# A change to a kernel

A Trainium2 kernel in Tile for eight cores. Each change is traced through the code before it is run; then its result is given, and at the end why.

## The inputs

From the reference program:

~~~python
D_MODEL = 1024
BATCH = 1
SEQ = 512
DEPTH = 1
CTX_LEN = 256
GRID_W = 64
NORM_EPS = 1e-6
A_GROUPS = 8
A_WIDTH = 1024
A_GW = A_WIDTH // A_GROUPS
A_CHUNK = 128
B_HEADS = 8
B_HEAD_DIM = 128
B_WIDTH = B_HEADS * B_HEAD_DIM
B_CHUNK = 64
SHORT_CONV = 3
D_FF = 2816
FFN_CONV = 3
OFF_K = 0
OFF_V = OFF_K + B_WIDTH
OFF_BA = OFF_V + B_WIDTH
OFF_Q = OFF_BA + 4 * B_HEADS
OFF_Z = OFF_Q + B_WIDTH
OFF_U = OFF_Z + B_WIDTH
OFF_AV = OFF_U + A_WIDTH
OFF_GA = OFF_AV + A_WIDTH
OFF_GB = OFF_GA + D_MODEL
IN_COLS = OFF_GB + D_MODEL
STATE_COLS = OFF_Q
kernel_name = 'hybrid_gmlp_gdn_dit_block'
_first_inputs = setup_float32
_narrow_inputs = setup_float32
~~~

The reference program's inputs, by name, type and shape, before any split over the cores:

~~~text
x: bfloat16 [1, 512, 1024]
c: bfloat16 [1, 1024]
ctx: bfloat16 [1, 256, 1024]
c_ctx: bfloat16 [1024]
w_mod: bfloat16 [1, 1024, 6144]
b_mod: bfloat16 [1, 6144]
norm1_g: bfloat16 [1, 1024]
w_in: bfloat16 [1, 1024, 8224]
conv_qkv: bfloat16 [1, 3, 3072]
a_log: bfloat16 [1, 2, 8]
dt_bias: bfloat16 [1, 2, 8]
onorm_g: bfloat16 [1, 128]
w_proj_b: bfloat16 [1, 1024, 1024]
a_ln_g: bfloat16 [1, 1024]
a_ln_b: bfloat16 [1, 1024]
a_ws: bfloat16 [1, 8, 128, 128]
a_bs: bfloat16 [1, 8, 128]
w_proj_a: bfloat16 [1, 1024, 1024]
w_out: bfloat16 [1, 1024, 1024]
norm2_g: bfloat16 [1, 1024]
w_up: bfloat16 [1, 1024, 5632]
ffn_conv_w: bfloat16 [1, 3, 2816]
ffn_conv_b: bfloat16 [1, 2816]
w_down: bfloat16 [1, 2816, 1024]
final_g: bfloat16 [1024]
~~~

## The kernel

This version passes the check below. Parts that the changes do not touch are left out, as marked.

~~~python
import numpy as np
import ml_dtypes
from concourse import mybir
import concourse.bass as bass
BF = mybir.dt.bfloat16
F32 = mybir.dt.float32
I32 = mybir.dt.int32
I16 = mybir.dt.int16
ALU = mybir.AluOpType
AF = mybir.ActivationFunctionType
G8 = [list(range(8))]
EPS = 1e-6
D = 1024
NB = 1056 + 1024
OFF_K, OFF_V, OFF_BA, OFF_Q = 0, 1024, 2048, 2080
OFF_Z, OFF_U, OFF_AV, OFF_GA = 3104, 4128, 5152, 6176
A8 = ("core_a", "core_b", "hbm")
LEVELS = [1, 2, 4, 8, 16, 32, 64]
def input_shard_spec():
    return {
        "x": (None, A8, None),
        "ctx": (None, A8, None),
# ... lines 23 to 38 left out
    def add(name, m):
        nonlocal pos
        cols[name] = (pos, pos + m.shape[1])
        pos += m.shape[1]
        mats.append(m.astype(np.float32))
# ... lines 44 to 58 left out
def kernel(tc, ins, outs):
    nc = tc.nc
    V, S, T, P = nc.vector, nc.scalar, nc.tensor, nc.gpsimd
# ... lines 62 to 66 left out
    ps = es.enter_context(tc.psum_pool(name="ps", bufs=1))
    es1 = ExitStack()
    eb = es1.enter_context(tc.sbuf_pool(name="eb", bufs=1))
    def bank(name, shape, dt=F32, tag="b"):
        return ps.tile(shape, dt, name=name, tag=tag, bufs={"b": 5, "f": 2, "a": 1}[tag])
    cur = [eb]
    def tile(name, shape, dt=BF, pool=None, tag=None):
        return (pool or cur[0]).tile(shape, dt, name=name, **({"tag": tag, "bufs": 1} if tag else {}))
# ... lines 75 to 77 left out
    def C(name):
        a, b = ccol[name]
        return cst[:, a:b]
# ... lines 81 to 88 left out
    def rows(eng, t, r0, ap, n=128):
        k = ap.shape[-1] // n
        eng.dma_start(out=t[r0 : r0 + k, 0:n], in_=ap.rearrange("o (k p) -> (o k) p", p=n))
# ... lines 92 to 103 left out
    dtb = tile("dtb", [128, 2])
    P.dma_start(out=alog[:], in_=ins["a_log"].rearrange("o d h -> o (d h)").broadcast_to([128, 2]))
    P.dma_start(out=dtb[:], in_=ins["dt_bias"].rearrange("o d h -> o (d h)").broadcast_to([128, 2]))
    cvp = tile("cvp", [3, 3, 128])
    P.dma_start(out=cvp[:], in_=ins["conv_qkv"][0].rearrange("t (w c) -> t w c", w=3)[:, :, bass.ds(pid * 128, 128)])
    nc.scalar.dma_start(out=cst[:, 256:], in_=ctab[:, 256:])
    def wslice(name, off, n=128):
        t = tile(name, [128, 8, n], tag=name)
        d = nc.sync.dma_start(out=t[:], in_=w_in[:, bass.ds(pid * n + off, n)].rearrange("(k p) f -> p k f", p=128))
        return t, d
# ... lines 114 to 130 left out
    def ld(eng, out_, in_):
        later.append(eng.dma_start(out=out_, in_=in_))
# ... lines 133 to 137 left out
    lnb = tile("lnb", [128, 128])
    ld(nc.sync, lnb[:], ins["a_ln_b"].broadcast_to([128, 128]))
    ong = tile("ong", [128, 128])
    ld(nc.sync, ong[:], ins["onorm_g"].broadcast_to([128, 128]))
    wm2 = tile("wm2", [128, 8, 512])
    ld(nc.sync, wm2[:], w_mod[:, bass.ds(pid * 512 + 2048, 512)].rearrange("(k p) f -> p k f", p=128))
# ... lines 144 to 151 left out
    def big(name, src, k, n, pool=None):
        t = tile(name, [128, k, n], pool=pool)
        for h in range(0, k, 2):
            later.append(nc.sync.dma_start(out=t[:, h : h + 2, :], in_=src[h * 128 : (h + 2) * 128, :].rearrange("(k p) f -> p k f", p=128)))
        return t
    wpa = big("wpa", ins["w_proj_a"][0], 8, 1024, sb)
    wpb = big("wpb", ins["w_proj_b"][0], 8, 1024, sb)
    wo = big("wo", ins["w_out"][0], 8, 1024, sb)
    xg = tile("xg", [128, 8, 8, 64], pool=sb)
    cg = tile("cg", [128, 8, 8, 32], pool=sb)
# ... lines 162 to 169 left out
    def open_cc(stack, tiles):
        ccx[0] = stack.enter_context(tc.collective(replica_groups=G8, shared_outs=[t[:] for t in tiles], sems=len(tiles)))
        ccx[1] = iter(ccx[0].sems)
    es2 = ExitStack()
    open_cc(es2, allout)
    def gather(dst, src, pat="R p f -> S p R f", rearr=False):
        cc = ccx[0]
        sem = next(ccx[1])
        inc = cc.remote_dma_broadcast_einops(dst, src, remote_sem=sem, **{"rearrange" if rearr else "repeat": pat})
        cc.wait_inc(sem, inc, acquire=[dst])
    def order(i_, j_, cls=mybir.DependencyClass.NoSync):
        tc.add_manual_dep(i_.ins, j_.ins.name, mybir.DependencyInfo(cls, mybir.DependencyReason.DATA), reason="order")
        return i_
    def nosync(i_, j_):
        return order(i_, j_)
    def sync(i_, j_):
        return order(i_, j_, mybir.DependencyClass.Sync)
    def warm(n, after):
        p = bank("warm", [128, 512], F32, "f")
        for _ in range(n):
            after = nosync(T.matmul(p[:], C("id"), cst[:, 0:512], start=True, stop=True), after)
        return after
    def rsqrt(x, shape, name):
        y = tile(name + "_y", shape, F32)
        t = tile(name + "_t", shape, F32)
        V.tensor_scalar(t[:].bitcast(I32), x.bitcast(I32), 1, None, ALU.logical_shift_right)
        V.tensor_scalar(y[:].bitcast(I32), t[:].bitcast(I32), -1, 0x5F3759DF, ALU.mult, ALU.add)
        for _ in range(2):
            V.scalar_tensor_tensor(t[:], x, -0.5, y[:], ALU.mult, ALU.mult)
            V.tensor_tensor(t[:], t[:], y[:], ALU.mult)
            V.scalar_tensor_tensor(y[:], t[:], 1.5, y[:], ALU.add, ALU.mult)
        return y
    pws = {}
    for nm_, e_ in (("m", -0.5), ("p", 0.5)):
        t_ = tile("pw" + nm_, [128, 1], F32, pool=sb)
        V.memset(t_[:], e_)
        pws[e_] = t_
    def power(x, shape, name, e, op0=None, s0=0.0):
        y = tile(name, shape, F32)
        if op0 is not None:
            P.tensor_scalar(y[:], x, s0, None, op0)
            x = y[:]
        return y, P.tensor_tensor(y[:], x, pws[e][0 : shape[0], 0:1].broadcast_to(shape), ALU.pow)
    sqj = tile("sqj", [96, D], tag="sqj")
    ssa = tile("ssa", [96, 2], F32)
    sq_i = S.activation(sqj[:, 0:512], xin[:, 0:512], AF.Square, accum_out=ssa[:, 0:1])
    V.tensor_tensor_reduce(sqj[:, 512:1024], xin[:, 512:1024], xin[:, 512:1024], 1.0, D * EPS, ALU.mult, ALU.add, ssa[:, 1:2])
    Yt = [[tile(f"Y{d}{l}", [128, 6, 128], pool=sb, tag=f"Y{d}{l}") for l in range(6)] for d in range(2)]
# ... lines 218 to 225 left out
    th = tile("cth", [128, 16], F32)
    nosync(S.activation(th[:], pT[:, 0:16], AF.Tanh, scale=0.5), sq_i)
    V.scalar_tensor_tensor(th[:], th[:], 1.0, pT[:, 0:16], ALU.add, ALU.mult)
    cT = tile("cT", [128, 8, 2], pool=sb)
    cT_i = V.tensor_scalar(cT[:].rearrange("p k v -> p v k"), th[:].rearrange("p (v k) -> p v k", v=2), 0.5, None, ALU.mult)
    ssx = tile("ssx", [96, 1], F32)
    ssx_i = nosync(V.tensor_scalar(ssx[:], ssa[:, 0:1], ssa[:, 1:2], 1.0 / D, ALU.add, ALU.mult), cT_i)
    rsx, rsx_i = power(ssx[:], [96, 1], "rsx", -0.5)
    nosync(rsx_i, zero_i)
    xn = tile("xn", [96, D], tag="xn")
    xn_i = V.tensor_scalar(xn[:, 0:512], xin[:, 0:512], rsx[:], None, ALU.mult)
# ... lines 237 to 241 left out
    pnp = bank("pnp", [128, 10], BF)
    nosync(T.transpose(pnp[:], prn[:, :], cst[0:10, 0:10]), m1_i)
    pN = tile("pN", [128, 10], F32)
    nosync(V.tensor_copy(pN[:], pnp[:]), xn_i)
    n1T, b1T = pN[:, 0:8], pN[:, 8:10]
    m1s = tile("m1s", [128, 2, 2], F32)
    V.tensor_tensor(m1s[:], m1p[:], b1T.unsqueeze(2).broadcast_to([128, 2, 2]), ALU.add)
    fl = lambda t: t[:].rearrange("p a b -> p (a b)")
    fl3 = lambda t: t[:].rearrange("p r a b -> p r (a b)")
    gather(m1g[:], fl(m1s))
    cxp = bank("cxp", [128, 8, 32], BF)
    for k in range(8):
# ... lines 254 to 259 left out
    A1 = tile("A1", [128, 8, 2], F32)
    V.scalar_tensor_tensor(A1[:], m1v[:, 8:16, :], 1.0, n1T.unsqueeze(2).broadcast_to([128, 8, 2]), ALU.add, ALU.mult)
    xts = tile("xts", [128, 8, 64])
    cts = tile("cts", [128, 8, 32])
    ctf = tile("ctf", [128, 8, 32], F32)
    bc = lambda ap, n: ap.broadcast_to([128, 8, n])
    V.tensor_tensor(ctf[:], cxp[:], bc(A1[:, :, 1:2], 32), ALU.mult)
    V.tensor_tensor(cts[:], ctf[:], bc(m1v[:, 0:8, 1:2], 32), ALU.add)
    gather(fl3(cg), fl(cts))
    gate = None
    for k in range(8):
# ... lines 271 to 274 left out
        pgate = ins_
    gather(fl3(xg), fl(xts))
    def pg(i_):
        tc.add_manual_dep(i_.ins, pgate.ins.name, mybir.DependencyInfo(mybir.DependencyClass.Sync, mybir.DependencyReason.DATA), reason="keep the queue free")
        return i_
    def tok_mm(outf, h, nt, w, after=None):
        for t in range(nt):
            for k in range(8):
                i_ = T.matmul(outf(t), h[:, k, 128 * t : 128 * t + 128], w[:, k, :], start=k == 0, stop=k == 7)
                if after is not None:
                    order(i_, after)
        return i_
    pe = [None]
    def pe_order(i_):
        if pe[0] is not None:
            order(i_, pe[0])
        pe[0] = i_
        return i_
    def mm(o, l, r, start, stop):
        return pe_order(T.matmul(o, l, r, start=start, stop=stop))
    def tr(o, i_):
        return pe_order(T.transpose(o, i_, C("id")))
    fills = []
    def fill(n):
        for _ in range(min(n, len(fills))):
            fills.pop(0)()
    hx = tile("hx", [128, 8, 512])
    hc = tile("hc", [128, 8, 256])
# ... lines 303 to 307 left out
    for l, d in yz[4:]:
        nosync(zero(l, d), hc_i)
    for k in range(8):
        hx_i = V.tensor_copy(hx[:, k, :].rearrange("p (r f) -> p r f", r=8), xg[:, :, k, :])
    wbs = tile("wbs", [128, 8, 4])
    pg(P.tensor_copy(wbs[:].unsqueeze(3), wba[:].rearrange("p k (c h) -> p k c h", h=8)[:, :, :, bass.ds(pid, 1)]))
    cvtp = bank("cvtp", [128, 3, 4], BF, "f")
    cvT = tile("cvT", [128, 3, 3], F32)
    dg = tile("dg", [128, 9, 128])
    def proj_c(w, h, n, tag):
        st = {}
        def go(k):
            if k == 0:
                st["p"] = bank("pj", [128, n], F32, tag)
            mm(st["p"][:].rearrange("p (r f) -> p r f", r=8), w[:, k, :], h[:, :, k, :], k == 0, k == 7)
            if k == 7:
                st["r"] = eb.tile([128, n], BF, name="cvr", tag=f"cvr{n}", bufs=2)
                st["i"] = S.activation(st["r"][:], st["p"][:], AF.Copy)
        return st, [lambda k=k: go(k) for k in range(8)]
    def conv_c(st, wi, n, dst, tag, after=None):
        s2 = {}
        def go(k):
            r = st["r"]
            if k == 0:
                s2["y"] = bank("cv", [128, n], F32, tag)
            y = s2["y"]
            if k == 0:
                mm(y[:], dg[:, 3 * wi + 1, :], r[:], True, False)
            elif k == 1:
                mm(y[:, 1:n], dg[:, 3 * wi, :], r[:, 0 : n - 1], False, False)
            else:
                mm(y[:, 0 : n - 1], dg[:, 3 * wi + 2, :], r[:, 1:n], False, True)
                u = eb.tile([128, n], BF, name="cvu", tag=f"cvu{n}", bufs=2)
                t_ = s2["t"] = S.activation(u[:], y[:], AF.Tanh, scale=0.5)
                if after is not None:
                    nosync(t_, after[0])
                s2["v"] = V.scalar_tensor_tensor(dst, u[:], 1.0, y[:], ALU.add, ALU.mult)
        return s2, [lambda k=k: go(k) for k in range(3)]
    def run(ts):
        for t_ in ts:
            t_()
    def toks(src, n, nm, tag, evac):
        st = {}
        def go(t):
            if t == 0:
                st["tp"] = bank("tp" + nm, [128, n, 128], BF, tag)
            tr(st["tp"][:, t, :], src[:, t * 128 : (t + 1) * 128])
            if t == n - 1:
                evac(st["tp"])
        return [lambda t=t: go(t) for t in range(n)]
    def proj_tm(w, tag, st):
        def go(t, k):
            if t == 0 and k == 0:
                st["p"] = bank("pt", [128, 4, 128], F32, tag)
            st["i"] = mm(st["p"][:, t, :], hx[:, k, 128 * t : 128 * t + 128], w[:, k, :], k == 0, k == 7)
        return [lambda t=t, k=k: go(t, k) for t in range(4) for k in range(8)]
    def proj_cm(w, j0, tag, done):
        st = {}
        def go(b, k):
            if b == 0 and k == 0:
                st["p"] = bank("pu", [128, 512], F32, tag)
            mm(st["p"][:, 256 * b : 256 * b + 256].rearrange("p (r f) -> p r f", r=4), w[:, k, j0 : j0 + 128], xg[:, 4 * b : 4 * b + 4, k, :], k == 0, k == 7)
            if b == 1 and k == 7:
                done(st["p"])
        return [lambda b=b, k=k: go(b, k) for b in range(2) for k in range(8)]
    kT = tile("kT", [128, 768])
    qT = tile("qT", [128, 512])
    vT = tile("vT", [128, 768])
    st_kc, t_kc = proj_c(wk, cg, 256, "b")
    st_kx, t_kx = proj_c(wk, xg, 512, "b")
    pe[0] = warm_i
    run(t_kc)
    for k in range(3):
        pe_order(T.transpose(cvtp[:, k, 0:3], cvp[:, k, :], cst[0:3, 0:3]))
    V.tensor_copy(cvT[:], cvtp[:, :, 0:3])
    for i in range(9):
        i_ = V.tensor_scalar(dg[:, i, :], C("id"), cvT[:, i // 3, i % 3 : i % 3 + 1], None, ALU.mult)
        if i > 2:
            order(i_, hx_i)
    run(conv_c(st_kc, 0, 256, kT[:, 0:256], "b")[1])
    xrp = bank("xrp", [128, 8, 64], BF, "b")
    xrp_0 = None
    for k in range(8):
        i_ = pe_order(T.transpose(xrp[:, k, :], xin[0:64, k * 128 : (k + 1) * 128], cst[0:64, 0:64]))
        xrp_0 = xrp_0 or i_
    xT = tile("xT", [128, 8, 64], pool=sb)
    xrp_c = V.tensor_copy(xT[:], xrp[:])
    run(t_kx)
    kcv, t_ = conv_c(st_kx, 0, 512, kT[:, 256:768], "b")
    run(t_)
    bap = bank("bap", [128, 6, 4])
    for t in range(6):
        for k in range(8):
            src = hc[:, k, 128 * t : 128 * t + 128] if t < 2 else hx[:, k, 128 * t - 256 : 128 * t - 128]
            mm(bap[:, t, :], src, wbs[:, k, :], k == 0, k == 7)
    za = tile("za", [128, 6, 2], F32)
    V.tensor_tensor(za[:], bap[:, :, 2:4], dtb[:].unsqueeze(1).broadcast_to([128, 6, 2]), ALU.add)
    zab = tile("zab", [128, 6, 2], F32)
    zab_i = V.scalar_tensor_tensor(zab[:], za[:], -1.0, za[:], ALU.mult, ALU.min)
    tb = tile("tb", [128, 6, 2], F32)
    tb_i = S.activation(tb[:], bap[:, :, 0:2], AF.Tanh, scale=0.5)
    S.activation(zab[:], zab[:], AF.Exp)
    eal = tile("eal", [128, 2], F32)
    nosync(S.activation(eal[:], alog[:], AF.Exp), pgate)
    zln = tile("zln", [128, 6, 2], F32)
    ln_i = nosync(S.activation(zln[:], zab[:], AF.Ln, bias=1.0), kcv["t"])
    nosync(ln_i, tb_i)
    lexp_i = nosync(S.activation(one1[:], one1[:], AF.Exp), ln_i)
    sq = tile("rksq", [128, 6, 128], tag="rksq")
    order(V.tensor_tensor(sq[:].rearrange("p t f -> p (t f)"), kT[:], kT[:], ALU.mult), zab_i)
    beta = tile("beta", [128, 2, 6], F32)
    V.tensor_scalar(beta[:].rearrange("p d t -> p t d"), tb[:], -0.5, -0.5, ALU.mult, ALU.add)
    av = {}
    t_av = proj_tm(wav, "a", av)
    run(t_av[0:16])
    ssp = bank("rkssp", [128, 6])
    for t in range(6):
        mm(ssp[:, t : t + 1], sq[:, t, :], C("ones")[:, 0:1], True, True)
    kss = tile("rkss", [128, 6], F32)
    V.tensor_scalar(kss[:], ssp[:], 4 * EPS, None, ALU.add)
    rk2 = tile("rk2", [128, 6], F32)
    V.reciprocal(rk2[:], kss[:])
    njs = tile("njs", [128, 2, 6], F32)
    V.tensor_tensor(njs[:], beta[:], rk2[:].unsqueeze(1).broadcast_to([128, 2, 6]), ALU.mult)
    kk = []
    for t0, n in ((0, 4), (4, 2)):
        b_ = bank("kk", [128, n, 128])
        for t in range(n):
            c = slice((t0 + t) * 128, (t0 + t + 1) * 128)
            mm(b_[:, t, :], kT[:, c], kT[:, c], True, True)
        kk.append(b_)
    kkj = tile("kkj", [128, 2, 6, 128], tag="kkj")
    kj = lambda d, a, n: njs[:, d, a : a + n].unsqueeze(2).broadcast_to([128, n, 128])
    ka_i = V.tensor_tensor(kkj[:, 0, 0:4, :], kk[0][:], kj(0, 0, 4), ALU.mult)
    kb_i = V.tensor_tensor(kkj[:, 0, 4:6, :], kk[1][:], kj(0, 4, 2), ALU.mult)
    V.scalar_tensor_tensor(zln[:], za[:], 0.0, zln[:], ALU.max, ALU.add)
    g = tile("g", [128, 2, 6], F32)
    g_i = V.scalar_tensor_tensor(
        g[:].rearrange("p d t -> p t d"), zln[:], -1.0, eal[:].unsqueeze(1).broadcast_to([128, 6, 2]), ALU.mult, ALU.mult
    )
    for i_ in (ka_i, kb_i):
        nosync(i_, g_i)
    st_vc, t_vc = proj_c(wv, cg, 256, "f")
    st_vx, t_vx = proj_c(wv, xg, 512, "f")
    run(t_vc)
    gt = tile("gt", [128, 2, 6, 128], tag="gt")
    E = tile("E", [128, 2, 6, 128])
# ... lines 455 to 465 left out
    gl = tile("gl", [128, 12])
    nosync(P.tensor_copy(gh[:], gf), gtp_i)
    gl_i = P.tensor_tensor(gl[:], gf, gh[:], ALU.subtract)
    qk4 = tile("qk4", [128, 6], F32)
    nosync(P.tensor_scalar(qk4[:], kss[:], 0.25, None, ALU.mult), gl_i)
    irk, _ = power(qk4[:], [128, 6], "irk", 0.5)
    for d in range(2):
        e0 = bank("e0", [128, 2, 128])
        st = C("sb" if d else "sf")
        mm(e0[:], st, gt[:, d, 0:2, :], True, True)
        S.activation(E[:, d, 0:2, :], e0[:], AF.Exp)
        e1 = bank("e1", [128, 4, 128])
        mm(e1[:], C("id"), C("nb" if d else "nf").unsqueeze(1).broadcast_to([128, 4, 128]), True, False)
        mm(e1[:], st, gt[:, d, 2:6, :], False, True)
        e_i = S.activation(E[:, d, 2:6, :], e1[:], AF.Exp)
        if d == 0:
            run(t_av[16:24])
    for t in (4, 5):
        nosync(S.activation(kkj[:, 1, t, :], kk[1][:, t - 4, :], AF.Copy, scale=njs[:, 1, t : t + 1]), e_i)
    for i_ in (ka_i, kb_i):
        nosync(i_, gtv_i)
    order(V.tensor_tensor(kkj[:, 1, 0:4, :], kk[0][:], kj(1, 0, 4), ALU.mult), gtv_i)
    cup = bank("cup", [128, 36])
    for o, m_, a, n in ((0, "tf", 0, 6), (6, "tb", 6, 6), (12, "sf", 0, 6), (18, "sb", 6, 6), (24, "ones", 0, 12)):
        mm(cup[:, o : o + n], C(m_), gh[:, a : a + n], True, False)
        mm(cup[:, o : o + n], C(m_), gl[:, a : a + n], False, True)
    ex = tile("ex", [128, 3, 2, 6], F32)
    ex_i = S.activation(ex[:].rearrange("p a d t -> p (a d t)"), cup[:], AF.Exp)
    nosync(ex_i, e_i)
    MT = tile("MT", [128, 2, 6, 128])
    for d in range(2):
# ... lines 497 to 502 left out
    P.tensor_tensor(jx[:], js[:], ex[:, 1], ALU.mult)
    run(t_av[24:32])
    va = tile("va", [128, 4, 128])
    lst = tile("lst", [128, 2, 4], F32)
    for t in range(4):
        g_i = S.activation(va[:, t, :], av["p"][:, t, :], AF.Gelu_apprx_tanh, accum_out=lst[:, 0, t : t + 1])
        nosync(g_i, ex_i)
    gelu_i = [g_i]
    Ti = [tile(f"Ti{d}", [128, 6, 128]) for d in range(2)]
    Ri = [tile(f"Ri{d}", [128, 6, 128]) for d in range(2)]
    idb = C("id").unsqueeze(1).broadcast_to([128, 6, 128])
    for d in range(2):
        nosync(P.tensor_copy(Ti[d][:], idb), hc_i)
        nosync(P.tensor_copy(Ri[d][:], idb), hc_i)
    def half(ap, hi, s):
        v = ap.rearrange("p m (b h s) -> p m b h s", h=2, s=s)
        return v[:, :, :, 1 if hi else 0, :]
    def wide(ap, s):
        return ap.rearrange("p (b s) -> p b s", s=s).unsqueeze(1).broadcast_to([128, 6, 64 // s, s])
    chains = {}
    def chained(key, i_):
        if key in chains:
            order(i_, chains[key])
        chains[key] = i_
        return i_
    def first_level(d):
        tcol = half(Ti[d][:], d == 1, 1)
        yp = bank("yp", [128, 6, 64, 1])
        for m in range(6):
            mm(yp[:, m], MT[:, d, m, :], tcol[:, m], True, True)
        chained("v", V.copy_predicated(tcol, wide(C(f"{'mb' if d else 'mf'}1").bitcast(I16), 1), yp[:]))
    def first_r(d):
        rcol, msk = half(Ri[d][:], d == 0, 1), C(f"{'mf' if d else 'mb'}1")
        if d:
            return chained("v", V.copy_predicated(rcol, wide(msk.bitcast(I16), 1), half(MT[:, d], d == 0, 1)))
        r1 = tile(f"r1{d}", [128, 6, 64, 1])
        P.tensor_tensor(r1[:], half(MT[:, d], d == 0, 1), wide(msk, 1), ALU.mult)
        return P.tensor_tensor(rcol, rcol, r1[:], ALU.add)
    Ys = {}
    def step_y(d, s):
        Y = Yt[d][LEVELS.index(s) - 1]
        tcol = half(Ti[d][:], d == 1, s)
        yp = bank("yp", [128, 6, 64 // s, s])
        for m in range(6):
            mm(yp[:, m], MT[:, d, m, :], tcol[:, m], True, True)
        chained("v", V.tensor_tensor(half(Y[:], d == 1, s), yp[:], wide(C(f"{'mb' if d else 'mf'}{s}"), s), ALU.mult))
        Ys[d] = Y
    pend = {}
    def pre_z(d, s):
        if s < 64:
            tcol = half(Ti[d][:], d == 1, s)
            zp = pend["z", d] = bank("zp", [128, 6, 64 // s, s])
            if d:
                mm(zp[:], C("id"), tcol, True, False)
    def step_z(d, s):
        if s == 64:
            return
        tcol, yc = half(Ti[d][:], d == 1, s), half(Ys[d][:], d == 1, s)
        zp = pend["z", d]
        for m in range(6):
            mm(zp[:, m], Ri[d][:, m, :], yc[:, m], d == 0, d == 0 or m == 5)
        if d:
            chained("s", S.copy(tcol, zp[:]))
        else:
            chained("v", V.tensor_tensor(tcol, tcol, zp[:], ALU.add))
    def step_w(d, s):
        rcol = half(Ri[d][:], d == 0, s)
        wp = bank("wp", [128, 6, 64 // s, s])
        if d:
            mm(wp[:], C("id"), rcol, True, False)
        for m in range(6):
            mm(wp[:, m], Ys[d][:, m, :], rcol[:, m], d == 0, d == 0 or m == 5)
        if d:
            chained("s", S.copy(rcol, wp[:]))
        else:
            chained("v", V.tensor_tensor(rcol, rcol, wp[:], ALU.add))
# ... lines 579 to 584 left out
    QK = tile("QK", [128, 2, 4, 128], tag="xn")
    QKj = tile("QKj", [128, 2, 4, 128])
    qss = tile("rqss", [128, 4], F32)
    rq2 = tile("rq2", [128, 4], F32)
    col = lambda ap, n: ap.unsqueeze(2).broadcast_to([128, n, 128])
    def ev_k(tp):
        S.copy(ktok[:], tp[:])
        for d in range(2):
            nosync(P.tensor_tensor(nkg[:, d], ktok[:], col(nex[:, d], 6), ALU.mult), r0_i)
        for d in range(2):
            P.tensor_tensor(kd[:, d], ktok[:], col(jx[:, d], 6), ALU.mult)
    def ev_v(tp):
        for t in range(6):
            S.activation(vs[:, t, :], tp[:, t, :], AF.Copy, scale=irk[:, t : t + 1])
    def ev_q(tp):
        S.copy(qtok[:], tp[:])
        for d in range(2):
            P.tensor_tensor(qg[:, d], qtok[:], col(ex[:, 0, d, 2:6], 4), ALU.mult)
    qn = {}
    def q_norm(t):
        if t == 0:
            sq = tile("rqsq", [128, 4, 128])
            V.tensor_tensor(sq[:].rearrange("p t f -> p (t f)"), qT[:], qT[:], ALU.mult)
            qn["sq"], qn["p"] = sq, bank("rqssp", [128, 4], F32, "f")
        mm(qn["p"][:, t : t + 1], qn["sq"][:, t, :], C("ones")[:, 0:1], True, True)
        if t == 3:
            V.tensor_scalar(qss[:], qn["p"][:], 4 * EPS, None, ALU.add)
            V.tensor_scalar(rq2[:], qss[:], 16384.0 * EPS, None, ALU.mult)
    def qk_mm(t):
        if t == 0:
            qn["k"] = bank("qk", [128, 4, 128], F32, "f")
        mm(qn["k"][:, t, :], kT[:, (t + 2) * 128 : (t + 3) * 128], qT[:, t * 128 : (t + 1) * 128], True, True)
    def qk_done(d):
        for t in range(4):
            S.activation(QKj[:, d, t, :], qn["k"][:, t, :], AF.Copy, scale=js[:, d, t + 2 : t + 3])
        P.tensor_tensor(QK[:, d], QKj[:, d], E[:, d, 2:6, :], ALU.mult)
    st_q, t_q = proj_c(wq, xg, 512, "f")
    lt = {}
    awT = tile("awT", [128, 128])
    pB = tile("pB", [128, 34], F32, pool=sb)
    sc = tile("sc", [128, 128])
    def mix_a():
        p = bank("awp", [128, 128], BF, "f")
        tr(p[:], aw[:])
        S.copy(awT[:], p[:])
    def mix_b():
        p = bank("scp", [128, 128], F32, "f")
        mm(p[:], lnb[:], awT[:], True, False)
        mm(p[:], C("ones")[0:1, :], absr[:], False, True)
        S.copy(sc[:], p[:])
    def late_a():
        p = bank("prbp", [128, 34], BF, "f")
        pe_order(T.transpose(p[:, 0:21], prb[:], cst[0:21, 0:21]))
        for j in range(3):
            pe_order(T.transpose(p[:, 22 + 4 * j : 26 + 4 * j], ffp[:, j * 128 : (j + 1) * 128], cst[0:4, 0:4]))
        S.copy(pB[:, 0:21], p[:, 0:21])
        S.copy(pB[:, 22:34], p[:, 22:34])
    zs_ = {}
    t_z = proj_tm(wz, "a", zs_)
    zz = tile("zz", [128, 4, 128])
    zt = tile("zt", [128, 4, 128])
    def z_done():
        p = zs_["p"]
        S.activation(zt[:], p[:], AF.Tanh, scale=0.5)
        V.scalar_tensor_tensor(zz[:].rearrange("p t f -> p (t f)"), zt[:].rearrange("p t f -> p (t f)"), 1.0, p[:].rearrange("p t f -> p (t f)"), ALU.add, ALU.mult)
        P.tensor_tensor(zz[:], zz[:], ong[:].unsqueeze(1).broadcast_to([128, 4, 128]), ALU.mult)
    def zf(n):
        return [t_z.pop(0) for _ in range(n)]
    fills += t_vx[4:] + t_q
    fills += toks(kT, 6, "k", "f", ev_k)
    fills += conv_c(st_vc, 1, 256, vT[:, 0:256], "f", gelu_i)[1]
    fills += zf(3)
    fills += conv_c(st_vx, 1, 512, vT[:, 256:768], "f", gelu_i)[1]
    fills += zf(4)
    fills += conv_c(st_q, 2, 512, qT[:], "f", gelu_i)[1]
    fills += zf(8)
    fills += toks(vT, 6, "v", "f", ev_v)
    fills += zf(6)
    fills += toks(qT, 4, "q", "f", ev_q)
    fills += zf(4)
    fills += [lambda t=t: q_norm(t) for t in range(4)]
    fills += [mix_a]
    fills += zf(7)
    fills += [lambda t=t: qk_mm(t) for t in range(4)]
    first_level(0)
    r0_i = first_r(0)
    run(t_vx[:4])
    first_level(1)
    fill(2)
    step_y(0, 2)
    first_r(1)
    fill(2)
    step_y(1, 2)
    fill(2)
    for n_, s in enumerate(LEVELS[1:]):
        pre_z(0, s)
        pre_z(1, s)
        step_z(0, s)
        fill(1)
        step_w(0, s)
        fill(2)
        step_z(1, s)
        fill(2)
        if s < 64:
            step_y(0, 2 * s)
        fill(2)
        step_w(1, s)
        fill(2)
        if s < 64:
            step_y(1, 2 * s)
        fill(3)
        if n_ == 0:
            vsq = tile("vsq", [128, 128])
            for t in range(4):
                S.activation(vsq[:], va[:, t, :], AF.Square, accum_out=lst[:, 1, t : t + 1])
            gather(lsg[:], fl(lst))
    uT = tile("uT", [128, 512])
    gs = tile("gs", [128, 2, 512], tag="wk")
    t_u = proj_cm(wu, 0, "f", lambda p: S.activation(uT[:], p[:], AF.Gelu_apprx_tanh))
    def g_done(p, j):
        S.activation(gs[:, j, :], p[:], AF.Tanh, scale=0.5)
        gather(gag[j][:], gs[:, j, :], "R p (S f) -> S p R f", True)
    t_g = [t_ for j in range(2) for t_ in proj_cm(wg, j * 128, "f", lambda p, j=j: g_done(p, j))]
    A2 = tile("A2", [128, 8], F32, pool=sb)
    vln = tile("vln", [128, 4, 128])
    us = tile("us", [128, 4, 128])
    m2v = m2g[:].rearrange("p r j -> p (r j)")
    def late_m(j):
        if j == 0:
            lt["m"] = bank("m2p", [128, 4], F32, "f")
        for k in range(8):
            mm(lt["m"][:, j : j + 1], wm2[:, k, j * 128 : (j + 1) * 128], cT[:, k, 0:1], k == 0, k == 7)
    def late_done():
        m2s = tile("m2s", [128, 4], F32)
        V.tensor_tensor(m2s[:], lt["m"][:], pB[:, 16:20], ALU.add)
        gather(m2g[:], m2s[:])
        V.scalar_tensor_tensor(A2[:], m2v[:, 16:24], 1.0, pB[:, 0:8], ALU.add, ALU.mult)
    def ln_stats():
        lsum = tile("lsum", [128, 8], F32)
        V.tensor_reduce(lsum[:], lsg[:].rearrange("p r f -> p f r"), axis=mybir.AxisListType.X, op=ALU.add)
        V.tensor_scalar(lsum[:], lsum[:], 1.0 / D, None, ALU.mult)
        lvar = tile("lvar", [128, 4], F32)
        P.tensor_tensor(lvar[:], lsum[:, 0:4], lsum[:, 0:4], ALU.mult)
        P.tensor_tensor(lvar[:], lsum[:, 4:8], lvar[:], ALU.subtract)
        lrs, _ = power(lvar[:], [128, 4], "lrs", -0.5, ALU.add, EPS)
        for t in range(4):
            V.tensor_scalar(vln[:, t, :], va[:, t, :], lsum[:, t : t + 1], lrs[:, t : t + 1], ALU.subtract, ALU.mult)
    def mix_c():
        p = bank("smp", [128, 4, 128], F32, "f")
        for t in range(4):
            mm(p[:, t, :], vln[:, t, :], awT[:], True, True)
        V.scalar_tensor_tensor(us[:], p[:], pB[:, 20:21], sc[:].unsqueeze(1).broadcast_to([128, 4, 128]), ALU.mult, ALU.add)
        V.tensor_tensor(us[:].rearrange("p t f -> p (t f)"), us[:].rearrange("p t f -> p (t f)"), uT[:], ALU.mult)
        gather(usg[:], us[:].rearrange("p t f -> p (t f)"), "R p (S f) -> S p R f", True)
    WU = tile("WU", [128, 2, 6, 256])
    AT = tile("AT", [128, 2, 6, 128], tag="gt")
    GT = tile("GT", [128, 2, 4, 128], tag="sqj")
    St = tile("St", [128, 2, 6, 128], tag="kkj")
    orders = ([0, 1, 2, 3, 4, 5], [1, 0, 5, 4, 3, 2])
    def wu_part(i):
        for d in range(2):
            m0 = min(orders[d][i], orders[d][i + 1])
            wu_p = bank("wup", [128, 2, 256])
            for e in range(2):
                mm(wu_p[:, e, 0:128], Ri[d][:, m0 + e, :], nkg[:, d, m0 + e, :], True, True)
                mm(wu_p[:, e, 128:256], Ri[d][:, m0 + e, :], vs[:, m0 + e, :], True, True)
            (S.copy if d else V.tensor_copy)(WU[:, d, m0 : m0 + 2, :], wu_p[:])
    def at_part(i):
        if not 0 < i < 5:
            return
        for d in range(2):
            m = orders[d][i]
            ap_ = bank("atp", [128, 128])
            mm(ap_[:], WU[:, d, m, 0:128], kd[:, d, m, :], True, True)
            V.scalar_tensor_tensor(AT[:, d, m, :], C("id"), ex[:, 2, d, m : m + 1], ap_[:], ALU.mult, ALU.add)
    def st_part(i):
        for d in range(2):
            m = orders[d][i]
            sp = bank("sp", [128, 128])
            mm(sp[:], kd[:, d, m, :], WU[:, d, m, 128:256], True, i == 0)
            if i > 0:
                mm(sp[:], AT[:, d, m, :], St[:, d, m, :], False, True)
            nxt = orders[d][i + 1]
            (S.copy if d else V.tensor_copy)(St[:, d, nxt, :], sp[:])
    def gt_part(i):
        for d in range(2):
            m = orders[d][i]
            gp = bank("gtp", [128, 128])
            mm(gp[:], qg[:, d, m - 2, :], C("id"), True, False)
            mm(gp[:], WU[:, d, m, 0:128], QK[:, d, m - 2, :], False, True)
            S.copy(GT[:, d, m - 2, :], gp[:])
    so = tile("so", [128, 4], F32)
    osq = tile("osq", [128, 2, 128])
    on = tile("on", [128, 4, 128])
    ops = {}
    def out_part(t):
        op = ops[t] = bank("op", [128, 128])
        mm(op[:], QK[:, 0, t, :], WU[:, 0, t + 2, 128:256], True, False)
        mm(op[:], QK[:, 1, t, :], WU[:, 1, t + 2, 128:256], False, False)
        mm(op[:], GT[:, 0, t, :], St[:, 0, t + 2, :], False, False)
        mm(op[:], GT[:, 1, t, :], St[:, 1, t + 2, :], False, True)
        S.activation(osq[:, t % 2], op[:], AF.Square, accum_out=so[:, t : t + 1])
        V.tensor_tensor(on[:, t, :], op[:], zz[:, t, :], ALU.mult)
    fill(len(fills))
    wu_part(0)
    qk_done(0)
    qk_done(1)
    wu_part(2)
    at_part(1)
    st_part(0)
    wu_part(4)
    st_part(1)
    z_done()
    fills += [mix_b] + t_u[:8] + [late_a] + t_u[8:] + [mix_c] + t_g
    at_part(2)
    fill(5)
    ln_stats()
    st_part(2)
    at_part(3)
    gt_part(3)
    fill(5)
    st_part(3)
    at_part(4)
    gt_part(4)
    fill(6)
    st_part(4)
    out_part(1)
    out_part(2)
    gt_part(2)
    gt_part(5)
    fill(4)
    out_part(0)
    out_part(3)
    for j in range(4):
        late_m(j)
    om = tile("om", [128, 4], F32)
    P.tensor_tensor(om[:, 1:3], so[:, 1:3], rq2[:, 1:3], ALU.add)
    ors = tile("ors", [128, 4], F32)
    P.tensor_tensor(ors[:, 1:3], om[:, 1:3], pws[-0.5][:, 0:1].broadcast_to([128, 2]), ALU.pow)
    om3, so3, rq3, or3 = [t_[:, 0:4:3] for t_ in (om, so, rq2, ors)]
    P.tensor_tensor(om3, so3, rq3, ALU.add)
    P.tensor_tensor(or3, om3, pws[-0.5][:, 0:1].broadcast_to([128, 2]), ALU.pow)
    dgo = tile("dgo", [128, 4, 128])
    for t in (1, 2, 0, 3):
        V.tensor_scalar(dgo[:, t, :], C("id"), ors[:, t : t + 1], 64.0 * 128.0**-0.5, ALU.mult, ALU.mult)
    fill(6)
    otp = bank("otp", [128, 512])
    for t in (1, 2, 0, 3):
        mm(otp[:, t * 128 : t * 128 + 128], on[:, t, :], dgo[:, t, :], True, True)
    oT = tile("oT", [128, 512])
    S.copy(oT[:, 0:256], otp[:, 0:256])
    S.copy(oT[:, 256:512], otp[:, 256:512])
    late_done()
    gather(og[:], oT[:], "R p (S f) -> S p R f", True)
    fill(len(fills))
    wu_src = ins["w_up"][0].rearrange("(k p) f -> p k f", p=128)
    yts = [(d, l) for l in range(6) for d in range(2)]
    def ytile(i_, name, shape):
        return tile(name, shape, pool=sb, tag="Y%d%d" % yts[i_])
    wup = [[], []]
    for e in range(2):
        for i in range(4):
            t_ = ytile(4 * e + i, f"wup{e}{i}", [128, 2, 352])
            nc.sync.dma_start(out=t_[:], in_=wu_src[:, 2 * i : 2 * i + 2, bass.ds(pid * 352 + 2816 * e, 352)])
            wup[e].append(t_)
    wdt = []
    for i in range(4):
        t_ = ytile(8 + i, f"wd{i}", [128, 3, 256])
        c = slice(256 * i, 256 * i + 256)
        nc.sync.dma_start(out=t_[:, 0:2, :], in_=ins["w_down"][0][0:256, c].rearrange("(k p) f -> p k f", p=128))
        nc.sync.dma_start(out=t_[0:96, 2, :], in_=ins["w_down"][0][256:352, c])
        wdt.append(t_)
    wupk = lambda e, k, a, n: wup[e][k // 2][:, k % 2, a : a + n]
    def proj64(w, src, tag):
        p = bank("p64", [128, 8, 64], F32, tag)
        for c in range(8):
            for k in range(8):
                mm(p[:, c, :], w[:, k, c * 128 : (c + 1) * 128], src[:, k, :], k == 0, k == 7)
        return p
    yap = proj64(wpa, usg, "f")
    mixa = tile("mixa", [128, 8, 64], pool=sb)
    mixa_i = V.scalar_tensor_tensor(mixa[:], gag[0][:], 1.0, yap[:], ALU.add, ALU.mult)
    es2.close()
    es1.close()
    lb = es.enter_context(tc.sbuf_pool(name="lb", bufs=1, reuse_waits="tile"))
    cur[0] = lb
    later.clear()
    mixb = tile("mixb", [128, 8, 64])
    x1 = tile("x1", [128, 8, 64], F32)
    xa = tile("xa", [128, 8, 64])
    q2 = tile("n2q", [128, 8, 64])
    act = [tile(f"act{h}", [128, 3, 256]) for h in range(2)]
    zpart = [tile(f"zpart{h}", [128, 8, 256]) for h in range(2)]
    h2g = [tile(f"h2g{i}", [128, 8, 4, 64]) for i in range(2)]
    zg = [tile(f"zg{h}", [128, 8, 8, 32]) for h in range(2)]
    fin = [tile(f"fin{h}", [32, 8, D]) for h in range(2)]
    r2g = tile("r2g", [128, 8, 64], F32)
    open_cc(es, h2g + [r2g] + zg + fin)
    hv = [slice(0, 4), slice(4, 8)]
    def proj64h(w, src, h):
        p = bank("p64", [128, 4, 64])
        for c in range(4):
            for k in range(8):
                mm(p[:, c, :], w[:, k, (4 * h + c) * 128 : (4 * h + c + 1) * 128], src[:, k, :], k == 0, k == 7)
        return p
    for h in range(2):
        p = proj64h(wpb, og, h)
        V.scalar_tensor_tensor(mixb[:, hv[h]], gag[1][:, hv[h]], 1.0, p[:], ALU.add, ALU.mult)
        V.tensor_tensor(mixb[:, hv[h]], mixa[:, hv[h]], mixb[:, hv[h]], ALU.add)
    sh2 = tile("sh2", [128, 8])
    V.tensor_copy(sh2[:], m2v[:, 8:16])
    cab = tile("cab", [128, 2, 3], F32)
    V.memset(cab[:], 0.0)
    cap = bank("cap", [128, 2, 3], F32, "f")
    for e in range(2):
        for j in range(3):
            n = 128 if j < 2 else 96
            for k in range(8):
                mm(cap[0:n, e, j : j + 1], wupk(e, k, j * 128, n), sh2[:, k : k + 1], k == 0, k == 7)
    for h in range(2):
        p = proj64h(wo, mixb, h)
        V.scalar_tensor_tensor(x1[:, hv[h]], p[:], 0.5, m2v[:, hv[h]].unsqueeze(2).broadcast_to([128, 4, 64]), ALU.mult, ALU.mult)
        V.tensor_tensor(x1[:, hv[h]], x1[:, hv[h]], xT[:, hv[h]], ALU.add)
        xa_i = V.tensor_tensor(xa[:, hv[h]], x1[:, hv[h]], A2[:, hv[h]].unsqueeze(2).broadcast_to([128, 4, 64]), ALU.mult)
        gather(fl3(h2g[h]), xa[:, hv[h], :].rearrange("p a b -> p (a b)"))
        S.activation(q2[:, hv[h]], x1[:, hv[h]], AF.Square)
    pp = bank("n2p", [128, 64])
    for k in range(8):
        n2_i = mm(pp[:], C("ones"), q2[:, k, :], k == 0, k == 7)
    n2m = tile("n2m", [128, 64], F32)
    n2m_i = V.tensor_scalar(n2m[:], pp[:], 1.0 / D, EPS, ALU.mult, ALU.add)
    r2 = rsqrt(n2m[:], [128, 64], "n2")
    gather(r2g[:], r2[:])
    V.tensor_copy(cab[:, :, 0:2], cap[:, :, 0:2])
    V.tensor_copy(cab[0:96, :, 2:3], cap[0:96, :, 2:3])
    pv = pB[:, 22:34].rearrange("p (j t) -> p j t", t=4)
    ca = cab[:, 0, :]
    aB = tile("aB", [128, 3], F32)
    V.tensor_tensor(aB[:], pv[:, :, 0], pv[:, :, 1], ALU.add)
    V.tensor_tensor(aB[:], aB[:], pv[:, :, 2], ALU.add)
    V.tensor_tensor(aB[:], aB[:], ca, ALU.mult)
    V.tensor_tensor(aB[:], aB[:], pv[:, :, 3], ALU.add)
    aE = tile("aE", [128, 2, 3], F32)
    for h in range(2):
        V.scalar_tensor_tensor(aE[:, h, :], pv[:, :, 2 * h], -1.0, ca, ALU.mult, ALU.mult)
    for h in range(2):
        b0 = 31 * h
        for j in range(3):
            n = 128 if j < 2 else 96
            pa = bank("fa", [128, 8, 33])
            for k in range(8):
                T.matmul(pa[0:n], wupk(0, k, j * 128, n), h2g[k // 4][:, :, k % 4, b0 : b0 + 33], start=k == 0, stop=k == 7)
            pb = bank("fb", [128, 8, 32])
            for k in range(8):
                T.matmul(pb[0:n], wupk(1, k, j * 128, n), h2g[k // 4][:, :, k % 4, 32 * h : 32 * h + 32], start=k == 0, stop=k == 7)
            u = lb.tile([128, 8, 33], F32, name="fa_u", tag="fa_u", bufs=2)
            V.tensor_tensor(u[0:n], pa[0:n], r2g[0:n, :, b0 : b0 + 33], ALU.mult)
            a = lb.tile([128, 8, 32], F32, name="fa_s", tag="fa_s", bufs=2)
            cw = [pv[0:n, j, t : t + 1] for t in range(4)]
            S.activation(a[0:n], u[0:n, :, h : h + 32], AF.Identity, scale=cw[1], bias=aB[0:n, j : j + 1])
            if h == 0:
                V.scalar_tensor_tensor(a[0:n, :, 1:32], u[0:n, :, 0:31], cw[0], a[0:n, :, 1:32], ALU.mult, ALU.add)
                V.scalar_tensor_tensor(a[0:n], u[0:n, :, 1:33], cw[2], a[0:n], ALU.mult, ALU.add)
                ed = a[0:n, :, 0:1]
            else:
                V.scalar_tensor_tensor(a[0:n], u[0:n, :, 0:32], cw[0], a[0:n], ALU.mult, ALU.add)
                V.scalar_tensor_tensor(a[0:n, :, 0:31], u[0:n, :, 2:33], cw[2], a[0:n, :, 0:31], ALU.mult, ALU.add)
                ed = a[0:n, :, 31:32]
            V.tensor_scalar(ed, ed, aE[0:n, h, j : j + 1], None, ALU.add)
            ga = lb.tile([128, 256], BF, name="ga", tag="ga", bufs=2)
            S.activation(ga[0:n], a[0:n].rearrange("p r f -> p (r f)"), AF.Gelu_apprx_tanh)
            bb = lb.tile([128, 8, 32], F32, name="fb_s", tag="fb_s", bufs=2)
            V.tensor_tensor(bb[0:n], pb[0:n], r2g[0:n, :, 32 * h : 32 * h + 32], ALU.mult)
            bf = bb[0:n].rearrange("p r f -> p (r f)")
            if h == 1 and j == 2:
                V.scalar_tensor_tensor(act[h][0:n, j, :], bf, cab[0:n, 1, j : j + 1], ga[0:n], ALU.add, ALU.mult)
            else:
                P.tensor_scalar(bf, bf, cab[0:n, 1, j : j + 1], None, ALU.add)
                P.tensor_tensor(act[h][0:n, j, :], bf, ga[0:n], ALU.mult)
    for h in range(2):
        for c in range(8):
            dp = bank("dp", [128, 256])
            for j in range(3):
                n = 128 if j < 2 else 96
                T.matmul(dp[:], wdt[c // 2][0:n, j, c % 2 * 128 : c % 2 * 128 + 128], act[h][0:n, j, :], start=j == 0, stop=j == 2)
            if c % 2:
                S.activation(zpart[h][:, c, :], dp[:], AF.Copy, scale=m2v[:, 24 + c : 25 + c])
            else:
                V.tensor_scalar(zpart[h][:, c, :], dp[:], m2v[:, 24 + c : 25 + c], None, ALU.mult)
        gather(zg[h][:], zpart[h][:], "R p c (S f) -> S p R c f", True)
    for h in range(2):
        t0 = slice(32 * h, 32 * h + 32)
        zs = bank("zs", [128, 8, 32], F32, "f")
        for r in range(8):
            T.matmul(zs[:], C("id"), zg[h][:, r], start=r == 0, stop=r == 7)
        x2 = tile(f"x2{h}", [128, 8, 32], F32)
        V.tensor_tensor(x2[:], zs[:], x1[:, :, t0], ALU.add)
        q3 = tile(f"q3{h}", [128, 8, 32])
        S.activation(q3[:], x2[:], AF.Square)
        xo = tile(f"xo{h}", [128, 8, 32])
        V.tensor_tensor(xo[:], x2[:], pB[:, 8:16].unsqueeze(2).broadcast_to([128, 8, 32]), ALU.mult)
        s3 = bank("s3", [32, 1], F32, "f")
        for k in range(8):
# ... lines 988 to 996 left out
        fo_i = S.activation(fo[:, 4:8], fps[1][:], AF.Copy, scale=r3[:])
        gather(fin[h][:], fo[:].rearrange("p a b -> p (a b)"))
    for h in range(2):
        o_i = nc.sync.dma_start(out=out[0].rearrange("(r h p) d -> h p r d", h=2, p=32)[h], in_=fin[h][:])
# ... lines 1001 to 1003 left out
~~~

## The check

Each version is built for the chip and then run in the instruction-level simulator with its race detector on. The run must end, and the outputs must be finite and agree with the reference within bounds. A version can fail by a data race, a semaphore race, a deadlock, NaN or inf, wrong values, a read of memory that it has not written, or a refusal by the build. The simulator fills memory that was never written with NaN and refuses most reads of bytes that still belong to an earlier tile. Tile gives a tile its slot at its first write; tiles of one tag take their slots in the order in which the code first writes them, while other ready work may be reordered; a deadlock over slots is found when the kernel is built.

## Change 1, to the kernel above

~~~diff
--- before.py
+++ after.py
@@ -393,8 +393,6 @@
     xT = tile("xT", [128, 8, 64], pool=sb)
     xrp_c = V.tensor_copy(xT[:], xrp[:])
     run(t_kx)
-    kcv, t_ = conv_c(st_kx, 0, 512, kT[:, 256:768], "b")
-    run(t_)
     bap = bank("bap", [128, 6, 4])
     for t in range(6):
         for k in range(8):
@@ -406,7 +404,11 @@
     zab_i = V.scalar_tensor_tensor(zab[:], za[:], -1.0, za[:], ALU.mult, ALU.min)
     tb = tile("tb", [128, 6, 2], F32)
     tb_i = S.activation(tb[:], bap[:, :, 0:2], AF.Tanh, scale=0.5)
-    S.activation(zab[:], zab[:], AF.Exp)
+    ze_i = S.activation(zab[:], zab[:], AF.Exp)
+    kcv, t_ = conv_c(st_kx, 0, 512, kT[:, 256:768], "b")
+    run(t_)
+    nosync(kcv["t"], ze_i)
+    order(kcv["v"], zab_i)
     eal = tile("eal", [128, 2], F32)
     nosync(S.activation(eal[:], alog[:], AF.Exp), pgate)
     zln = tile("zln", [128, 6, 2], F32)
@@ -655,16 +657,16 @@
     fills += conv_c(st_vc, 1, 256, vT[:, 0:256], "f", gelu_i)[1]
     fills += zf(3)
     fills += conv_c(st_vx, 1, 512, vT[:, 256:768], "f", gelu_i)[1]
-    fills += zf(4)
+    fills += zf(2)
     fills += conv_c(st_q, 2, 512, qT[:], "f", gelu_i)[1]
-    fills += zf(8)
+    fills += zf(3)
     fills += toks(vT, 6, "v", "f", ev_v)
-    fills += zf(6)
+    fills += zf(2)
     fills += toks(qT, 4, "q", "f", ev_q)
-    fills += zf(4)
+    fills += zf(2)
     fills += [lambda t=t: q_norm(t) for t in range(4)]
     fills += [mix_a]
-    fills += zf(7)
+    fills += zf(2)
     fills += [lambda t=t: qk_mm(t) for t in range(4)]
     first_level(0)
     r0_i = first_r(0)
@@ -689,10 +691,10 @@
             step_y(0, 2 * s)
         fill(2)
         step_w(1, s)
-        fill(2)
+        fill(1)
         if s < 64:
             step_y(1, 2 * s)
-        fill(3)
+        fill(2)
         if n_ == 0:
             vsq = tile("vsq", [128, 128])
             for t in range(4):
@@ -786,32 +788,33 @@
         S.activation(osq[:, t % 2], op[:], AF.Square, accum_out=so[:, t : t + 1])
         V.tensor_tensor(on[:, t, :], op[:], zz[:, t, :], ALU.mult)
     fill(len(fills))
+    fills += t_z + [z_done, mix_b] + t_u[:8] + [late_a] + t_u[8:] + [mix_c] + t_g
     wu_part(0)
-    qk_done(0)
-    qk_done(1)
+    fill(3)
     wu_part(2)
     at_part(1)
     st_part(0)
+    qk_done(0)
     wu_part(4)
     st_part(1)
-    z_done()
-    fills += [mix_b] + t_u[:8] + [late_a] + t_u[8:] + [mix_c] + t_g
+    qk_done(1)
+    fill(3)
     at_part(2)
     fill(5)
     ln_stats()
     st_part(2)
     at_part(3)
     gt_part(3)
+    gt_part(2)
     fill(5)
     st_part(3)
     at_part(4)
     gt_part(4)
-    fill(6)
+    gt_part(5)
+    fill(5)
     st_part(4)
     out_part(1)
     out_part(2)
-    gt_part(2)
-    gt_part(5)
     fill(4)
     out_part(0)
     out_part(3)
@@ -875,12 +878,20 @@
     q2 = tile("n2q", [128, 8, 64])
     act = [tile(f"act{h}", [128, 3, 256]) for h in range(2)]
     zpart = [tile(f"zpart{h}", [128, 8, 256]) for h in range(2)]
-    h2g = [tile(f"h2g{i}", [128, 8, 4, 64]) for i in range(2)]
+    h2g = [tile(f"h2g{i}", [128, 8, 2, 64]) for i in range(4)]
     zg = [tile(f"zg{h}", [128, 8, 8, 32]) for h in range(2)]
     fin = [tile(f"fin{h}", [32, 8, D]) for h in range(2)]
     r2g = tile("r2g", [128, 8, 64], F32)
     open_cc(es, h2g + [r2g] + zg + fin)
     hv = [slice(0, 4), slice(4, 8)]
+    sh2 = tile("sh2", [128, 8])
+    V.tensor_copy(sh2[:], m2v[:, 8:16])
+    gH = tile("gH", [128, 8], F32)
+    V.tensor_scalar(gH[:], m2v[:, 0:8], 0.5, None, ALU.mult)
+    gA = tile("gA", [128, 8], F32)
+    V.tensor_tensor(gA[:], gH[:], A2[:], ALU.mult)
+    xA = tile("xA", [128, 8, 64], F32)
+    P.tensor_tensor(xA[:], xT[:], A2[:].unsqueeze(2).broadcast_to([128, 8, 64]), ALU.mult)
     def proj64h(w, src, h):
         p = bank("p64", [128, 4, 64])
         for c in range(4):
@@ -891,8 +902,18 @@
         p = proj64h(wpb, og, h)
         V.scalar_tensor_tensor(mixb[:, hv[h]], gag[1][:, hv[h]], 1.0, p[:], ALU.add, ALU.mult)
         V.tensor_tensor(mixb[:, hv[h]], mixa[:, hv[h]], mixb[:, hv[h]], ALU.add)
-    sh2 = tile("sh2", [128, 8])
-    V.tensor_copy(sh2[:], m2v[:, 8:16])
+    for h in range(4):
+        p = bank("p64q", [128, 2, 64])
+        ks = (2 * h, 2 * h + 1)
+        for k2 in ks:
+            for k in range(8):
+                mm(p[:, k2 % 2, :], wo[:, k, k2 * 128 : (k2 + 1) * 128], mixb[:, k, :], k == 0, k == 7)
+        for k2 in ks:
+            V.scalar_tensor_tensor(xa[:, k2, :], p[:, k2 % 2, :], gA[:, k2 : k2 + 1], xA[:, k2, :], ALU.mult, ALU.add)
+        gather(fl3(h2g[h]), xa[:, 2 * h : 2 * h + 2, :].rearrange("p a b -> p (a b)"))
+        for k2 in ks:
+            V.scalar_tensor_tensor(x1[:, k2, :], p[:, k2 % 2, :], gH[:, k2 : k2 + 1], xT[:, k2, :], ALU.mult, ALU.add)
+        S.activation(q2[:, 2 * h : 2 * h + 2], x1[:, 2 * h : 2 * h + 2], AF.Square)
     cab = tile("cab", [128, 2, 3], F32)
     V.memset(cab[:], 0.0)
     cap = bank("cap", [128, 2, 3], F32, "f")
@@ -901,13 +922,6 @@
             n = 128 if j < 2 else 96
             for k in range(8):
                 mm(cap[0:n, e, j : j + 1], wupk(e, k, j * 128, n), sh2[:, k : k + 1], k == 0, k == 7)
-    for h in range(2):
-        p = proj64h(wo, mixb, h)
-        V.scalar_tensor_tensor(x1[:, hv[h]], p[:], 0.5, m2v[:, hv[h]].unsqueeze(2).broadcast_to([128, 4, 64]), ALU.mult, ALU.mult)
-        V.tensor_tensor(x1[:, hv[h]], x1[:, hv[h]], xT[:, hv[h]], ALU.add)
-        xa_i = V.tensor_tensor(xa[:, hv[h]], x1[:, hv[h]], A2[:, hv[h]].unsqueeze(2).broadcast_to([128, 4, 64]), ALU.mult)
-        gather(fl3(h2g[h]), xa[:, hv[h], :].rearrange("p a b -> p (a b)"))
-        S.activation(q2[:, hv[h]], x1[:, hv[h]], AF.Square)
     pp = bank("n2p", [128, 64])
     for k in range(8):
         n2_i = mm(pp[:], C("ones"), q2[:, k, :], k == 0, k == 7)
@@ -933,10 +947,10 @@
             n = 128 if j < 2 else 96
             pa = bank("fa", [128, 8, 33])
             for k in range(8):
-                T.matmul(pa[0:n], wupk(0, k, j * 128, n), h2g[k // 4][:, :, k % 4, b0 : b0 + 33], start=k == 0, stop=k == 7)
+                T.matmul(pa[0:n], wupk(0, k, j * 128, n), h2g[k // 2][:, :, k % 2, b0 : b0 + 33], start=k == 0, stop=k == 7)
             pb = bank("fb", [128, 8, 32])
             for k in range(8):
-                T.matmul(pb[0:n], wupk(1, k, j * 128, n), h2g[k // 4][:, :, k % 4, 32 * h : 32 * h + 32], start=k == 0, stop=k == 7)
+                T.matmul(pb[0:n], wupk(1, k, j * 128, n), h2g[k // 2][:, :, k % 2, 32 * h : 32 * h + 32], start=k == 0, stop=k == 7)
             u = lb.tile([128, 8, 33], F32, name="fa_u", tag="fa_u", bufs=2)
             V.tensor_tensor(u[0:n], pa[0:n], r2g[0:n, :, b0 : b0 + 33], ALU.mult)
             a = lb.tile([128, 8, 32], F32, name="fa_s", tag="fa_s", bufs=2)
~~~

### Trace

1. The hunks, in order.
   - Hunks 1 and 2: `conv_c(st_kx, ...)` moves from before `bap` to after the Exp on `zab`. Two order edges are added, on `kcv["t"]` and `kcv["v"]`. It touches tag "b", `kT[:, 256:768]` and the `cvu512` slots.
   - Hunk 3: the `zf` counts change to 3, 2, 3, 2, 2, 2.
   - Hunk 4: two fill counts in the level loop shrink.
   - Hunk 5: the remaining `t_z` joins a new fill list. `z_done` becomes a fill, and `qk_done`, `gt_part` and the fill counts move. It touches tags "f", "b" and "a", `zz`, `QK` and `GT`.
   - Hunk 6: `h2g` becomes four tiles of [128, 8, 2, 64]. `gH`, `gA` and `xA` are new, and `sh2` is earlier.
   - Hunks 7 and 8: the `wo` projection runs as four quarters in `p64q` banks with four gathers, and the old half loop goes.
   - Hunk 9: the matmuls index `h2g[k // 2][:, :, k % 2, ...]`.

2. Do the moved conv's edges form a cycle? `kcv["t"]` follows `ze_i`. That follows `zab_i`, which needs the `bap` matmuls. These precede the conv matmuls in the `pe_order` chain. Later `ln_i` follows `kcv["t"]`, and `sq`, which reads `kT`, follows both `kcv["v"]` and `zab_i`. All edges point forward. `kT[:, 256:768]` is first read by `sq` and `kk`, both traced after `run(t_)`. In tag "b" (five slots) `bap` is open beside one `cv` bank, and the readers of `bap` do not need the conv. No cycle appears.

3. How many z pieces remain? `proj_tm` yields 4 * 8 = 32. The `zf` calls take 3+2+3+2+2+2 = 14, which leaves 18. `fill(len(fills))` first drains the old list. The new list is then z: items 1–18, `z_done`: 19, `mix_b`: 20, u0–u7: 21–28, `late_a`: 29, u8–u15: 30–37, `mix_c`: 38, and `t_g`: 39–70.

4. Is `zz` written before `out_part(1)` reads it? The fills before it are 3+3+5+5+5 = 21 items. The fifth call runs items 17–21: z, z, `z_done`, `mix_b`, u0. `z_done` is traced before `out_part(1)`, so the read has its producer.

5. Are `QK` and `WU` ready for the earlier `gt_part(2)` and `gt_part(5)`? `qk_done(1)` is traced before `gt_part(3)`. `gt_part(2)` uses m = 2 for d = 0 and m = 5 for d = 1. `wu_part(2)` writes 2,3 and 4,5, so both exist. `gt_part(5)` uses 5 and 2, written by `wu_part(4)` as 4,5 and 2,3. `GT` gets indices 0..3 in both directions before `out_part(0)`. These reads are covered.

6. Does holding the `qk` bank longer exhaust tag "f"? It is released by `qk_done(1)`. The only fills before that are z items 1–3, which use tag "a". The next "f" tile is `scp`, in item 20. That closes this stretch.

7. What is open in tag "f" when `late_m` starts? `bank` gives `{"b": 5, "f": 2, "a": 1}`, so "f" has two slots.
   - Item 21 (u0) does `st["p"] = bank("pu", [128, 512], F32, tag)` and writes it. It is read only at `if b == 1 and k == 7: done(st["p"])`, item 37.
   - `fill(4)` after `out_part(2)` runs items 22–25, u1 to u4. The total is 25.
   - `late_m(0)` then does `lt["m"] = bank("m2p", [128, 4], F32, "f")`. `scp` can be released by `S.copy(sc[:], p[:])`, so `m2p` gets the second slot.
   - Both slots are now open: `pu` half filled, and `m2p` until its reader.

8. What does the following `fill(6)` run? Items 26–31: u5, u6, u7, `late_a`, u8, u9. `late_a` does `p = bank("prbp", [128, 34], BF, "f")`. Its transpose is the first write and needs a third slot, so it must wait for `pu` or `m2p`.

9. Can `m2p` be released first? Its only reader is in `late_done`: `V.tensor_tensor(m2s[:], lt["m"][:], pB[:, 16:20], ALU.add)`. `late_done()` is traced after that `fill(6)`, so its read of `pB[:, 16:20]` depends on `S.copy(pB[:, 0:21], p[:, 0:21])` in `late_a`. That copy reads `prbp`, which is waiting for the slot. This path is a cycle.

10. Can `pu` be released first? Its reader is the Gelu activation into `uT`, after u15. Pieces u8 to u15 go through `mm`, which calls `pe_order`. The transposes of `late_a` also go through `pe_order`, so u8 is chained behind them. The scheduler cannot pull u8..u15 ahead. This path is also a cycle, and with both slots stuck there is no other "f" slot. 5 + 2 + 1 = 8 banks already fill PSUM's eight, as the Trainium skill's PSUM page gives them.

11. Was this order different before? The old list after `z_done` was `mix_b` 1, u0–u7 2–9, `late_a` 10, u8–u15 11–18, `mix_c` 19, g0 20. The fills before `late_m` were 5+5+6+4 = 20. So `late_a` and all of `t_u` had run, and beside `m2p` only the first g bank was open. No third bank was requested before `late_done`. The 18 z pieces and `z_done`, put at the list's head without enough extra fills, cause the shift: 25 items now end at u4.

12. Are the quarter matmuls sound? Each `k2` group in a `p64q` bank finishes before the next starts. The second start flag clears bits but not data, by the Trainium skill's PSUM page, so the finished half stays. Each `scalar_tensor_tensor` has one PSUM tensor, with `xA` or `xT` in SBUF. `P.tensor_tensor(xA...)` touches no PSUM.

13. Do the gathers match? `open_cc` gets 4+1+2+2 = 9 tiles and sems. The gathers are four `h2g`, one `r2g`, two `zg` and two `fin`, which is nine. `fl3(h2g[h])` is [128, 8, 128], and the source is 2*64 = 128 columns. Index k = 7 gives tile 3, column 1. This agrees.

14. Is the algebra kept? `gH` is 0.5 times the gate, `x1` = p*gH + xT, and `xa` = p*gH*A2 + xT*A2, equal to the old x1*A2 apart from rounding. `gH`, `gA` and `xA` are written before their reads. They add about 2 KiB per partition, and the total cannot be formed from the printed lines.

15. Forecast: the fault met first is the slot cycle of steps 7 to 10. It depends only on trace order, the two "f" slots, the `pB` data dependency and the `pe_order` edges, so it holds on every schedule. The build should find a deadlock when it schedules `prbp`, before any simulation. Nothing else traced fails earlier.

Verdict before the run: it deadlocks (chance of passing: 3 in 100).

### Result

The version deadlocked.

~~~text
concourse.bass_interp.DeadlockException: Deadlock detected!
Tile prbp_1317 (needed by I-1318, InstMatmult from kernel.py::639) is waiting for a slot of tag 'f' of pool 'ps' (bufs=2); all of that tag's slots are held by m2p_1270, pu_1228.
If the tiles on a line above must be live at the same time, raise bufs= for their tag or give some of them another tag.
Core 0, ins I-1319, InstMatmult from kernel.py::641 deadlocked waiting for instruction I-1318, InstMatmult from kernel.py::639 to start in instruction I-1319
Core 0, ins I-1320, InstMatmult from kernel.py::641 deadlocked waiting for instruction I-1318, InstMatmult from kernel.py::639 to start in instruction I-1320
Core 0, ins I-1320, InstMatmult from kernel.py::641 deadlocked waiting for instruction I-1319, InstMatmult from kernel.py::641 to start in instruction I-1320
Core 0, ins I-1321, InstMatmult from kernel.py::641 deadlocked waiting for instruction I-1319, InstMatmult from kernel.py::641 to start in instruction I-1321
Core 0, ins I-1322, InstTensorCopy from kernel.py::642 deadlocked waiting for instruction I-1319, InstMatmult from kernel.py::641 to complete in instruction I-1322
Core 0, ins I-1322, InstTensorCopy from kernel.py::642 deadlocked waiting for instruction I-1321, InstMatmult from kernel.py::641 to complete in instruction I-1322
Core 0, ins I-1322, InstTensorCopy from kernel.py::642 deadlocked waiting for instruction I-1318, InstMatmult from kernel.py::639 to complete in instruction I-1322
Core 0, ins I-1322, InstTensorCopy from kernel.py::642 deadlocked waiting for instruction I-1320, InstMatmult 
~~~

## Trying a fix

Steps 7 to 10 found it: `prbp_1317`, first written by I-1318, waits for tag 'f' (bufs=2), held by `m2p_1270` and `pu_1228`; I-1322 is the blocked copy into `pB`. The message is cut. `late_a` must run before `pu` opens, without disturbing the other fill counts.

~~~diff
--- before.py
+++ after.py
@@ -789,5 +789,5 @@
         V.tensor_tensor(on[:, t, :], op[:], zz[:, t, :], ALU.mult)
     fill(len(fills))
-    fills += t_z + [z_done, mix_b] + t_u[:8] + [late_a] + t_u[8:] + [mix_c] + t_g
+    fills += t_z + [z_done, mix_b, late_a] + t_u + [mix_c] + t_g
     wu_part(0)
     fill(3)
~~~

`late_a` becomes item 21 of the 25 run before `late_m`; u0 to u3 follow. Then only `pu` and `m2p` are open, and `late_done` frees `m2p` before `smp` is requested. The total stays 70 and `z_done` stays item 19. Risks are a hidden fault in the later quarter projections, the SBUF total, and an edge on a left-out line; none shows in the printed code. Chance of passing: 85 in 100.

The patched version passed the check.

The run confirms that the slot cycle is gone and that no second fault lay behind it in the simulator; the patched version was not run on a chip. The patch cures the fault and keeps every hunk, giving up only `late_a`'s place between the halves of `t_u`. "`late_a` must run before `pu` opens" is too strong: giving `m2p` tag "a", free after `z_done`, would also break the cycle, though no run tested it.

## Why change 1 failed

When all slots of its tag are held, a tile waits until one is released, so some holder's release has to be independent of the waiting tile. The rule is in the code and the message. In the earlier kernel 20 items ran before `late_m`: `late_a` was the 10th and the last piece of `t_u` the 18th, so `prbp` and that `pu` were both released before `m2p` opened.

On a chip. The build stops while the instructions are being ordered, so no program exists and nothing reaches a chip.

The trace in hindsight. Steps 7 to 10 decided it: they show why neither holder can be released. Step 11 correctly gives what protected the earlier kernel. The result settles steps 7 to 10. The pass of the patched version, which keeps the moved conv, the four `h2g` tiles and the earlier `gt_part` calls, supports steps 2, 5, 12, 13 and 14 in the simulator, and also the space total that step 14 left open.

To carry over. When work is put at the head of a fill queue or fill counts change, recount which item each `fill` reaches, and list the open banks of each tag at every new bank. Where all slots are held, check that at least one holder's release does not depend on the tile that is waiting, whether by data, by an order edge such as the `pe_order` chain, or by a wait for another slot.
